# A change to a kernel

A Trainium2 kernel in raw Bass. Each change is traced through the code before it is run; then its result is given, and at the end why.

## The inputs

From the reference program:

~~~python
D_MODEL = 1024
BATCH = 1
SEQ = 256
DEPTH = 1
DEC_BATCH = 1
DEC_SEQ = 1024
PAST_LEN = 128
H_RET = 4
DK_RET = 128
DV_RET = 128
RET_CHUNK = 128
H_HG = 4
DK_HG = 128
DV_HG = 128
HG_CHUNK = 64
N_EXPERTS = 16
CAPACITY_FACTOR = 2
D_EXPERT = 2048
ROPE_BASE = 10000.0
NORM_EPS = 1e-6
RET_QK = H_RET * DK_RET
RET_V = H_RET * DV_RET
HG_K = H_HG * DK_HG
HG_V = H_HG * DV_HG
COL_SIZES = [RET_QK, RET_QK, RET_V, RET_V, HG_K, HG_V, HG_K, HG_K, HG_V, D_MODEL, D_MODEL]
D_IN = int(sum(COL_SIZES))
kernel_name = "hybrid_bidir_retention_hgrn2_ec_moe"
_drawn_inputs = setup_inputs
def setup_inputs(seed: int = 0) -> dict:
    key = jax.random.key(seed)
    ks = jax.random.split(key, 24)
    nrm = lambda k, shape, scale: jax.random.normal(k, shape, jnp.float32) * scale
    gain = lambda k, shape: 1.0 + 0.01 * jax.random.normal(k, shape, jnp.float32)
    L, D = DEPTH, D_MODEL
    return {
        "x_prompt": nrm(ks[0], (BATCH, SEQ, D), 1.0),
        "x_sample": nrm(ks[1], (DEC_BATCH, DEC_SEQ, D), 1.0),
        "c_prompt": nrm(ks[2], (BATCH, D), 1.0),
        "c_sample": nrm(ks[3], (DEC_BATCH, D), 1.0),
        "w_ada": nrm(ks[4], (L, D, 6 * D), 0.5 * D ** -0.5),
        "b_ada": nrm(ks[5], (L, 6 * D), 0.01),
        "g_pre1": gain(ks[6], (L, D)),
        "g_post1": gain(ks[7], (L, D)),
        "w_in": nrm(ks[8], (L, D, D_IN), D ** -0.5),
        "gn_ret": gain(ks[9], (L, RET_V)),
        "gn_hg": gain(ks[10], (L, HG_V)),
        "lb_logits": nrm(ks[11], (L + 1, HG_K), 0.5),
        "w_br_ret": nrm(ks[12], (L, RET_V, D), RET_V ** -0.5),
        "w_br_hg": nrm(ks[13], (L, HG_V, D), HG_V ** -0.5),
        "w_out": nrm(ks[14], (L, D, D), D ** -0.5),
        "g_pre2": gain(ks[15], (L, D)),
        "g_post2": gain(ks[16], (L, D)),
        "w_router": nrm(ks[17], (L, D, N_EXPERTS), D ** -0.5),
        "w_gate": nrm(ks[18], (L, N_EXPERTS, D, D_EXPERT), D ** -0.5),
        "w_up": nrm(ks[19], (L, N_EXPERTS, D, D_EXPERT), D ** -0.5),
        "w_down": nrm(ks[20], (L, N_EXPERTS, D_EXPERT, D), D_EXPERT ** -0.5),
    }
def setup_inputs(seed=0):
    import zlib
    import numpy as np
    out = dict(_drawn_inputs(seed))
    spreads = {}
    factors = {'g_pre1': 2.843,
     'g_post1': 3.163,
     'gn_ret': 6.272,
     'gn_hg': 5.029,
     'g_pre2': 2.682,
     'g_post2': 8.0}
    for name, (base, spread) in spreads.items():
        noise = np.random.default_rng([zlib.crc32(name.encode()), seed]).standard_normal(out[name].shape)
        drawn = base * np.exp(spread * noise) if base else spread * noise
        out[name] = __import__('jax').numpy.asarray(drawn.astype(out[name].dtype))
    for name, factor in factors.items():
        out[name] = (out[name] * factor).astype(out[name].dtype)
    return out
~~~

## The kernel

This version passes the check below. Parts that the changes do not touch are left out, as marked.

~~~python
from contextlib import ExitStack
import numpy as np
import concourse.bass as bass
from concourse import mybir
F32 = mybir.dt.float32
F32R = mybir.dt.float32r
U32 = mybir.dt.uint32
U8 = mybir.dt.uint8
ALU = mybir.AluOpType
ACT = mybir.ActivationFunctionType
AX_X = mybir.AxisListType.X
P = 128
D = 1024
KC = D // P
SEQS = (256, 1024)
NTOK = sum(SEQS)
NT = NTOK // P
# ... lines 18 to 27 left out
NE = 16
# ... lines 29 to 31 left out
BLKS = [(0, 512), (512, 512), (1024, 256)]
# ... lines 33 to 37 left out
def shape_constants():
# ... lines 39 to 55 left out
    masks = []
# ... lines 57 to 77 left out
def phase_modulation(nc, t):
    with ExitStack() as ctx:
        sb = lambda n, s, d=F32: ctx.enter_context(nc.sbuf_tensor(n, s, d))
        sems = []
        def sem(n):
            sems.append(ctx.enter_context(nc.semaphore("m_" + n)))
            return sems[-1]
        PER = 4
        PARTS = 3
        NJ = PARTS * PER
        QW = D // 4
        NW = 4
        NX = NT // 2
        COLS1 = 2 * PER
        x_sb = sb("x_sb", [P, NT, D])
# ... lines 93 to 97 left out
        bias = sb("bias", [P, PARTS, QW])
        mod = sb("mod", [P, PARTS, QW])
        post = sb("post", [P, QW])
        pre_cols = sb("pre_cols", [P, KC])
        lb_cols = sb("lb_cols", [P, 2, HEADS])
# ... lines 103 to 110 stand in the diff
        s_x = [sem(f"x{i}") for i in range(NX)]
        s_csilu, s_mod, s_modsb, s_col = sem("csilu"), sem("mod"), sem("modsb"), sem("col")
        s_cols, s_ss, s_var, s_rstd, s_xn = sem("cols"), sem("ss"), sem("var"), sem("rstd"), sem("xn")
# ... lines 114 to 120 stand in the diff
        def evacuate(eng, u):
            tl, hf = divmod(u, 2)
            g = TILE_GROUP[tl]
            eng.wait_ge(s_xt, u + 1)
            for c in range(4):
                cc = 4 * hf + c
                dst, src = t.hT[:, cc, tl * P:(tl + 1) * P], ps_x[u % 4][:, c * P:(c + 1) * P]
# ... lines 128 to 133 left out
        def tile_of(x, tl):
            return x[:, :, tl * P:(tl + 1) * P]
        blocks = ctx.enter_context(ExitStack())
        block = blocks.enter_context(nc.Block())
        @block.sync
        def _(sp):
            def load_w(j):
                if j >= NW:
                    sp.wait_ge(s_mod, j - NW + 1)
                sp.dma_start(w_ring[:, j % NW], w_ada[j // PER, j % PER]).then_inc(s_w[j % NW], 16)
# ... lines 144 to 153 stand in the diff
                o = 2 * i - FIRST_TILE[g]
                sp.dma_start(x_sb[:, 2 * i:2 * i + 2], rows[:, o:o + 2]).then_inc(s_x[i], 16)
# ... lines 156 to 183 stand in the diff
        def _(pe):
            def mod_rows(j):
                pe.wait_ge(s_w[j % NW], 16 * (j // NW + 1))
                v, i = divmod(j, PER)
                if i == 0 and v >= 2:
                    pe.wait_ge(s_modsb, v - 1)
                mm = ada_rows(pe, ps_mod[v % 2], c_pad, w_ring[:, j % NW], i)
                mm.then_inc(s_mod, 1)
            def columns():
                for v in range(2):
                    for h in range(2):
                        o = (2 * v + h) * P
                        mm = pe.transpose(ps_col[:, o:o + P], mod[:, v, h * P:(h + 1) * P], t.ident[:])
# ... lines 197 to 203 stand in the diff
                    cc = 4 * hf + c
                    mm = pe.transpose(ps_x[u % 4][:, c * P:(c + 1) * P], x_sb[:, tl, cc * P:(cc + 1) * P], t.ident[:])
                mm.then_inc(s_xt, 1)
            pe.wait_ge(s_csilu, 1)
            for j in range(COLS1):
                mod_rows(j)
# ... lines 210 to 220 stand in the diff
                act.dma_start(t.ident[:], t.c_ident).then_inc(s_small, 16)
                act.dma_start(pre_cols[:], t.g_pre1[0].rearrange("(c p) -> p c", p=P)).then_inc(s_small, 16)
# ... lines 223 to 227 left out
                for r in range(2):
                    act.dma_start(bias[r:P:32], t.b_ada[0][0:PARTS * D].rearrange("(v g x) -> g v x", g=4, x=QW)).then_inc(s_bias, 16)
                    act.dma_start(post[r:P:32], t.g_post1[0].rearrange("(g x) -> g x", x=QW)).then_inc(s_small, 16)
# ... lines 231 to 235 left out
            def squares(i):
                act.wait_ge(s_x[i], 16)
                for tl in (2 * i, 2 * i + 1):
                    act.drain()
                    act.activation(square[:, 0:D], x_sb[:, tl], ACT.Square,
                                   accum_out=ssum[:, tl:tl + 1]).then_inc(s_ss, 1)
            def root(i):
                act.wait_ge(s_var, i + 1)
                act.activation(ssum[:, 2 * i:2 * i + 2], ssum[:, 2 * i:2 * i + 2], ACT.Sqrt).then_inc(s_rstd, 1)
            def high(tl):
                act.wait_ge(s_xact, tl + 1)
                act.wait_ge(s_xdve, tl + 1)
# ... lines 248 to 270 stand in the diff
            pool.memset(c_pad[:], 0.0)
            pool.memset(bias[:], 0.0)
            pool.memset(post[:], 0.0)
            pool.drain()
            pool.sem_inc(s_zero, 1)
            for tl in range(1, NT, 2):
# ... lines 277 to 284 stand in the diff
                dve.wait_ge(s_lb, 2)
                dve.tensor_copy(t.head_cols[:, :, 0], lb_low[:])
# ... lines 287 to 289 left out
            def rows(v):
                dve.wait_ge(s_mod, PER * (v + 1))
                dve.tensor_tensor(mod[:, v], ps_mod[v % 2][:, 0:QW], bias[:, v], ALU.add).then_inc(s_modsb, 1)
            def scale_shift(scale, shift):
                dve.wait_ge(s_col, 1)
                for r in range(2):
                    sh, sc = (ps_col[:, 2 * P * x:2 * P * (x + 1)].rearrange("p (h g r) -> p g h r", h=2, g=4)[:, :, :, r]
# ... lines 297 to 302 left out
                dve.sem_inc(s_cols, 1)
            def gate_row(v):
                dve.drain()
                dve.tensor_tensor(post[:], mod[:, v], post[:], ALU.mult).then_inc(s_rows, 1)
            def norm(i):
                v = ssum[:, 2 * i:2 * i + 2]
                dve.wait_ge(s_ss, 2 * i + 2)
                dve.tensor_scalar(v, v, 1.0 / D, EPS, ALU.mult, ALU.add)
                dve.drain()
                dve.reciprocal(v, v).then_inc(s_var, 1)
# ... lines 313 to 353 stand in the diff
        psum = lambda n: ctx.enter_context(nc.psum_tensor(n, [P, 512], F32))
        t.head_sems = []
        def sem(n):
            t.head_sems.append(ctx.enter_context(nc.semaphore("h_" + n)))
            return t.head_sems[-1]
        rot, masks, leaves, ones = t.rot, t.masks, t.leaves, t.ones
        w_raw, w_low, w_high = t.w_raw, t.w_low, t.w_high
        h_high, h_low = t.h_high, t.h_low
# ... lines 362 to 386 left out
        rqdT = key_dec[:].rearrange("p d t x -> p d (t x)")
        tmp = rk_dec[:].rearrange("p d t x -> p (d t x)")[:, 0:512]
# ... lines 389 to 395 stand in the diff
        s_w = [sem(f"w{i}") for i in range(3)]
        s_high, s_low = sem("high"), sem("low")
        s_a, s_aact, s_adve = sem("a"), sem("aact"), sem("adve")
# ... lines 399 to 404 left out
        s_rec, s_sqrt, s_norm, s_out = sem("rec"), sem("sqrt"), sem("norm"), sem("out")
# ... lines 406 to 409 left out
        units = [(k, b) for k in ("ff", "fb", "q", "ih", "vr") for b in range(3)]
# ... lines 411 to 478 left out
        def bank_a(u):
            return ps_a[u % NA]
# ... lines 481 to 484 left out
        block = ctx.enter_context(nc.Block())
        @block.sync
        def _(sp):
            def load(n, k):
                before = former(n, k)
                if before is not None:
                    sp.wait_ge(s_a, unit_of(before[0], *last_unit[groups[before[1]]]) + 1)
                src = w_in[column_group[k], n] if n < HEADS else t.w_zv[first_gates[k][1]][first_gates[k][0]]
                sp.dma_start(w_raw[:, slot_of[k]], src).then_inc(s_w[slot_of[k]], 16)
# ... lines 494 to 499 stand in the diff
                sp.dma_start(ret_c[:], t.c_ret[n]).then_inc(s_in, 16)
# ... lines 501 to 506 left out
                for k in ("ff", "q", "fb"):
# ... lines 508 to 515 left out
        def _(pe):
            def project(n, kind, b):
                u = unit_of(n, kind, b)
                bank = bank_a(u)
                if u >= NA:
                    evacuated(pe, u - NA)
# ... lines 522 to 537 left out
                mm.then_inc(s_a, 1)
# ... lines 539 to 615 left out
            def outputs(n, mixer, pr, values, qd, st):
                for g in range(3):
# ... lines 618 to 620 left out
                    for x in range(m):
# ... lines 622 to 628 left out
                        for k, (lhs, rhs) in enumerate(ops):
                            mm = pe.matmul(bank_s(n, su)[:, x * P:(x + 1) * P], lhs, rhs,
# ... lines 631 to 643 stand in the diff
                    project(n, "q", b)
                project(n, "ih", 0)
# ... lines 646 to 648 left out
                project(n, "ih", 1)
                turn_values(n, "ih", 0)
                scores(n, 2)
                project(n, "ih", 2)
                turn_values(n, "ih", 1)
                project(n, "vr", 0)
                turn_values(n, "ih", 2)
                scores(n, 3)
                project(n, "vr", 1)
                turn_values(n, "vr", 0)
                scores(n, 4)
                project(n, "vr", 2)
                turn_values(n, "vr", 1)
                project(n, "qk", 0)
                turn_values(n, "vr", 2)
                scores(n, 5)
                project(n, "qk", 1)
# ... lines 666 to 703 left out
        def _(act):
            def high(n, k):
# ... lines 706 to 708 left out
                act.activation(w_high[:, s], w_raw[:, s], ACT.Copy).then_inc(s_high, 1)
            def forget(n, d, b):
                u = unit_of(n, "fb" if d else "ff", b)
                o, m = BLKS[b]
                act.wait_ge(s_a, u + 1)
# ... lines 714 to 721 left out
            def keep_values(n, kind, b):
                u = unit_of(n, kind, b)
                o, m = BLKS[b]
                act.wait_ge(s_a, u + 1)
# ... lines 726 to 738 left out
            def gate(n, kind, b):
                u = unit_of(n, kind, b)
                o, m = BLKS[b]
                act.wait_ge(s_a, u + 1)
# ... lines 743 to 792 left out
            def root(n, mixer):
                act.wait_ge(s_rec, 2 * n + mixer + 1)
                act.activation(rstd[:, mixer], rstd[:, mixer], ACT.Sqrt).then_inc(s_sqrt, 1)
            act.sem_inc(s_high, 1)
# ... lines 797 to 866 left out
            for b, (o, m) in enumerate(BLKS):
                u = unit_of(HEADS, "ff", b)
                act.wait_ge(s_a, u + 1)
# ... lines 870 to 872 left out
        def _(pool):
            for n in range(HEADS):
                for tl in range(NT):
                    x, p = tl % 2, tl // 2
                    pool.wait_ge(s_rm, n * NT + tl + 1)
                    if p >= 1:
                        pool.wait_ge(s_kd, 2 * (n * NT + tl - 1))
                        pool.wait_ge(s_t, turned(n, "qk", p - 1) + 1)
                    mc, ms = (m12[:, k].rearrange("p (a h x) -> p a h x", a=2, h=2) for k in range(2))
                    o = qk[:, x].rearrange("p a (h x) -> p a h x", h=2)
                    pool.tensor_tensor(o[:, :, 0], mc[:, :, 0], ms[:, :, 1], ALU.subtract)
                    pool.tensor_tensor(o[:, :, 1], ms[:, :, 0], mc[:, :, 1], ALU.add).then_inc(s_rot, 1)
        @block.vector
        def _(dve):
# ... lines 887 to 906 left out
            def keep_queries(n, b):
                u = unit_of(n, "q", b)
                o, m = BLKS[b]
                dve.wait_ge(s_a, u + 1)
# ... lines 911 to 913 left out
            def sub(n, i):
# ... lines 915 to 941 left out
                dve.sem_inc(s_sub, 1)
            def mul(n, i):
# ... lines 944 to 962 left out
                dve.sem_inc(s_mul, 1)
# ... lines 964 to 981 left out
            def spread(n):
# ... lines 983 to 985 left out
                dve.sem_inc(s_prob, 1)
            def rotate(n, p, x):
                u = unit_of(n, "qk", p)
                tl = 2 * p + x
                dve.wait_ge(s_a, u + 1)
# ... lines 991 to 1000 left out
                dve.sem_inc(s_rm, 1)
            def chain(n, su0, st, decay, between={}):
                for k in range(4):
# ... lines 1004 to 1016 left out
                    dve.sem_inc(s_sfree, 1)
                    if k in between:
                        rotate(n, *between[k])
                dve.sem_inc(s_state, 1)
# ... lines 1021 to 1026 left out
            def ret_probs(n):
# ... lines 1028 to 1034 left out
                dve.sem_inc(s_prob, 1)
# ... lines 1036 to 1065 left out
            def gate_outputs(n, mixer):
# ... lines 1067 to 1076 left out
                dve.sem_inc(s_out, 1)
            dve.sem_inc(s_low, 1)
            for k in ("fb", "q"):
                low(0, k)
                dve.sem_inc(s_low, 1)
            for n in range(HEADS):
                if n >= 1:
                    gate_outputs(n - 1, 0)
                    low(n, "fb")
                    dve.sem_inc(s_low, 1)
                    gate_outputs(n - 1, 1)
                    low(n, "q")
                    dve.sem_inc(s_low, 1)
# ... lines 1090 to 1092 left out
                dve.sem_inc(s_low, 1)
# ... lines 1094 to 1106 left out
                dve.sem_inc(s_low, 2)
# ... lines 1108 to 1115 left out
                dve.sem_inc(s_low, 1)
# ... lines 1117 to 1134 left out
                dve.sem_inc(s_low, 1)
# ... lines 1136 to 1141 left out
                dve.sem_inc(s_low, 1)
# ... lines 1143 to 1146 left out
                dve.sem_inc(s_low, 1)
# ... lines 1148 to 1154 left out
def split_products(pe, out, w_high, w_low, x_high, x_low, start, stop):
    pe.matmul(out, w_high, x_high, start=start, stop=False)
    pe.matmul(out, w_high, x_low, start=False, stop=False)
    return pe.matmul(out, w_low, x_high, start=False, stop=stop)
# ... lines 1159 to 1161 left out
def phase_branch_gates(nc, t):
    with ExitStack() as ctx:
        sb = lambda n, s, d=F32: ctx.enter_context(nc.sbuf_tensor(n, s, d))
        sem = lambda n: ctx.enter_context(nc.semaphore("z_" + n))
        w_raw, w_low, w_high = t.w_raw, t.w_low, t.w_high
# ... lines 1167 to 1174 left out
        QW = D // 4
# ... lines 1176 to 1179 left out
        ps_mod, ps_col = (ctx.enter_context(nc.psum_tensor(n, [P, 512], F32)) for n in ("ps_zm", "ps_zc"))
        s_wa = [sem(f"wa{i}") for i in range(2)]
        s_zero, s_pad, s_vec, s_ada, s_rows, s_col = (sem(n) for n in ("zero", "pad", "vec", "ada", "rows", "col"))
        w_ada = t.w_ada[0].rearrange("(p k) (v n) -> v k p n", k=KC, v=6)
        block = ctx.enter_context(nc.Block())
        @block.sync
        def _(sp):
            def load_a(j):
                if j >= 2:
                    sp.wait_ge(s_ada, j - 1)
                sp.dma_start(w_a[:, j % 2], w_ada[3 + j // KC, j % KC]).then_inc(s_wa[j % 2], 16)
# ... lines 1191 to 1202 left out
            for r in range(2):
                sp.dma_start(bias[r:P:32], t.b_ada[0][3 * D:5 * D].rearrange("(v g x) -> g v x", g=4, x=QW)).then_inc(s_vec, 16)
            with nc.allow_non_contiguous_dma(reason="a vector into columns, once"):
                sp.dma_start(pre_cols[:], t.g_pre2[0].rearrange("(c p) -> p c", p=P)).then_inc(s_vec, 16)
            load_a(0)
            load_a(1)
            for s in t.head_sems:
                sp.sem_clear(s)
# ... lines 1211 to 1220 stand in the diff
        @block.gpsimd
        def _(pool):
            pool.memset(c_pad[:], 0.0)
            pool.memset(bias[:], 0.0)
            pool.drain()
            pool.sem_inc(s_zero, 1)
        @block.tensor
        def _(pe):
            def ada(j):
                pe.wait_ge(s_wa[j % 2], 16 * (j // 2 + 1))
                if j == KC:
                    pe.wait_ge(s_rows, 1)
                k = j % KC
                for g in range(4):
                    mm = pe.matmul(ps_mod[32 * g:32 * g + 32, 0:QW], c_pad[:, k], w_a[:, j % 2, g * QW:(g + 1) * QW],
                                   start=(k == 0), stop=(k == KC - 1), tile_position=(0, 32 * g))
                mm.then_inc(s_ada, 1)
            def columns():
                pe.wait_ge(s_rows, 2)
                for v in range(2):
                    for h in range(2):
                        o = (2 * v + h) * P
                        mm = pe.transpose(ps_col[:, o:o + P], mod[:, v, h * P:(h + 1) * P], t.ident[:])
                mm.then_inc(s_col, 1)
            for k in range(1, NG):
# ... lines 1246 to 1248 left out
                for b, (o, m) in enumerate(BLKS):
                    u = 3 * (k - 1) + b
                    if u >= NB:
                        pe.wait_ge(s_sig, u - NB + 1)
                    for c in range(KC):
# ... lines 1254 to 1264 stand in the diff
            def high(k):
                s = SLOT[k % 3]
                if k >= 3:
                    act.wait_ge(s_w[k % 3], 16 * ((k - 3) // 3 + 1))
                act.activation(w_high[:, s], w_raw[:, s], ACT.Copy).then_inc(s_high, 1)
# ... lines 1270 to 1272 left out
            for k in range(1, NG):
                for b, (o, m) in enumerate(BLKS):
# ... lines 1275 to 1282 left out
        def _(dve):
            def rows(v):
                dve.wait_ge(s_ada, KC * (v + 1))
                dve.tensor_tensor(mod[:, v], ps_mod[:, 0:QW], bias[:, v], ALU.add).then_inc(s_rows, 1)
            def scale_shift():
                dve.wait_ge(s_col, 1)
                for r in range(2):
                    sh, sc = (ps_col[:, 2 * P * x:2 * P * (x + 1)].rearrange("p (h g r) -> p g h r", h=2, g=4)[:, :, :, r]
# ... lines 1291 to 1294 left out
                                             op0=ALU.add, op1=ALU.mult)
            for k in range(2, NG):
# ... lines 1297 to 1309 stand in the diff
        sb = lambda n, s, d=F32: ctx.enter_context(nc.sbuf_tensor(n, s, d))
        sem = lambda n: ctx.enter_context(nc.semaphore("g_" + n))
# ... lines 1312 to 1316 left out
        ps = [[ctx.enter_context(nc.psum_tensor(f"ps_g{i}{k}", [P, 512], F32)) for k in range(2)] for i in range(2)]
# ... lines 1318 to 1320 left out
        block = ctx.enter_context(nc.Block())
        @block.sync
        def _(sp):
            def load_sig(u):
                o, m = BLKS[u % 3]
# ... lines 1326 to 1333 left out
            sp.dma_start(t.gate1[:], t.gates_dram[0].unsqueeze(0).to_broadcast([P, 2, D])).then_inc(t.s_next, 16)
# ... lines 1335 to 1342 left out
        def _(pe):
            for u in range(NU):
                n, b = divmod(u, 3)
                o, m = BLKS[b]
                if u >= 2:
                    pe.wait_ge(s_free, u - 1)
                if b == 0:
                    pe.wait_ge(s_blow, n + 1)
                for z in range(2):
                    if n == 0:
                        pe.wait_ge(s_ylow, 2 * b + z + 1)
                    for c in range(HEADS):
                        mm = split_products(pe, ps[u % 2][z][:, 0:m], t.w_br_high[:, n % 2, z, c], t.w_br_low[:, n % 2, z, c],
                                            t.yT_high[:, 1 - z, c, o:o + m], t.yT_low[:, 1 - z, c, o:o + m],
                                            c == 0, c == HEADS - 1)
                mm.then_inc(s_mm, 1)
        @block.scalar
        def _(act):
            def rows_high(b, z):
                o, m = BLKS[b]
                act.activation(t.yT_high[:, 1 - z, :, o:o + m], t.yT[:, 1 - z, :, o:o + m], ACT.Copy).then_inc(s_yhigh, 1)
            def branch_high(o):
                if o % 2 == 0:
                    act.wait_ge(t.s_branch, 64 + 32 * (o // 2))
                else:
                    act.wait_ge(t.s_branch1, 32 * (o // 2 + 1))
                act.activation(t.w_br_high[:, o % 2], t.w_br[:, o % 2], ACT.Copy).then_inc(s_bhigh, 1)
            branch_high(0)
            for b in range(3):
                for z in range(2):
                    rows_high(b, z)
            for o in range(1, KC):
                branch_high(o)
        @block.vector
        def _(dve):
            def rows_low(b, z):
                o, m = BLKS[b]
                dve.wait_ge(s_yhigh, 2 * b + z + 1)
                dve.tensor_tensor(t.yT_low[:, 1 - z, :, o:o + m], t.yT[:, 1 - z, :, o:o + m], t.yT_high[:, 1 - z, :, o:o + m],
                                  ALU.subtract).then_inc(s_ylow, 1)
            def branch_low(o):
                dve.wait_ge(s_bhigh, o + 1)
                dve.tensor_tensor(t.w_br_low[:, o % 2], t.w_br[:, o % 2], t.w_br_high[:, o % 2], ALU.subtract).then_inc(s_blow, 1)
            def parts(u):
# ... lines 1387 to 1395 left out
                dve.sem_inc(s_part, 1)
# ... lines 1397 to 1410 left out
        def _(pool):
            for u in range(NU):
                o, m = BLKS[u % 3]
                pool.wait_ge(s_part, u + 1)
                pool.tensor_tensor(t.mergedT[:, u // 3, o:o + m], part[:, u % 2, 0, 0:m],
                                   part[:, u % 2, 1, 0:m], ALU.add).then_inc(s_add, 1)
def phase_residual(nc, t):
    with ExitStack() as ctx:
        sb = lambda n, s, d=F32: ctx.enter_context(nc.sbuf_tensor(n, s, d))
        sem = lambda n: ctx.enter_context(nc.semaphore("r_" + n))
        psum = lambda n: ctx.enter_context(nc.psum_tensor(n, [P, 512], F32))
# ... lines 1422 to 1442 left out
        def rows(tl):
            g = TILE_GROUP[tl]
            o = (tl - FIRST_TILE[g]) * P
            return xs[g][o:o + P]
        block = ctx.enter_context(nc.Block())
        @block.sync
        def _(sp):
            for tl in range(2):
                sp.dma_start(x[:, tl], rows(tl)).then_inc(s_x[tl], 16)
# ... lines 1452 to 1454 left out
            for tl in range(NT):
                if 2 <= tl + 2 < NT:
                    if tl >= 1:
                        sp.wait_ge(s["x1"], tl)
                    sp.dma_start(x[:, (tl + 2) % 3], rows(tl + 2)).then_inc(s_x[(tl + 2) % 3], 16)
# ... lines 1460 to 1471 left out
        def _(pool):
            pool.memset(zero[:], 0.0).then_inc(s["zero"], 1)
            for tl in range(NT):
                pool.wait_ge(s["scaled"], tl + 1)
                pool.wait_ge(s_x[tl % 3], 16 * (tl // 3 + 1))
                pool.tensor_tensor(x1[:, tl % 3], x1[:, tl % 3], x[:, tl % 3], ALU.add).then_inc(s["x1"], 1)
# ... lines 1478 to 1528 left out
        def _(act):
            def squares(tl):
                act.wait_ge(s["o"], tl + 1)
                for hf in range(2):
                    ins = act.activation(junk[:, hf * 512:(hf + 1) * 512], ps_o[tl % 2][hf][:], ACT.Square,
                                         accum_out=ss[:, 0, tl, hf:hf + 1])
                ins.then_inc(s["ss"], 1)
                act.wait_ge(s["var"], tl + 1)
                act.activation(std[:, 0, tl:tl + 1], var[:, 0, tl:tl + 1], ACT.Sqrt).then_inc(s["std"], 1)
            def norm(tl):
                act.wait_ge(s["x1"], tl + 1)
                act.drain()
                act.activation(junk[:], x1[:, tl % 3], ACT.Square, accum_out=ss[:, 1, tl, 0:1]).then_inc(s["ss2"], 1)
                act.wait_ge(s["var2"], tl + 1)
                act.activation(std[:, 1, tl:tl + 1], var[:, 1, tl:tl + 1], ACT.Sqrt)
                act.drain()
                if tl >= 2:
                    act.wait_ge(s_nd[tl % 2], 16 * (tl // 2))
                    act.wait_ge(s["t"], 2 * (tl - 1))
                act.activation(normed[:, tl % 2], x1[:, tl % 3], ACT.Identity, scale=std[:, 1, tl:tl + 1]).then_inc(s["n"], 1)
# ... lines 1549 to 1579 left out
        def _(dve):
            def split(tl):
# ... lines 1582 to 1588 left out
                dve.tensor_tensor(m_low[:, tl % 2], raw, cut[:, tl % 2], ALU.subtract).then_inc(s["mlow"], 1)
# ... lines 1590 to 1598 left out
            def scaled(tl):
# ... lines 1600 to 1610 left out
                dve.sem_inc(s["scaled"], 1)
# ... lines 1612 to 1625 left out
            for c in range(KC):
                dve.wait_ge(s["wohigh"], c + 1)
                dve.tensor_tensor(t.w_out_low[:, c], t.w_out_raw[:, c], t.w_out_high[:, c], ALU.subtract).then_inc(s["wolow"], 1)
# ... lines 1629 to 1667 left out
SPLIT = 4
# ... lines 1669 to 1679 left out
def phase_choice(nc, t):
    with ExitStack() as ctx:
        sb = lambda n, s, d=F32: ctx.enter_context(nc.sbuf_tensor(n, s, d))
        sem = lambda n: ctx.enter_context(nc.semaphore("c_" + n))
        CS, CP = CAPS[1], CAPS[0]
# ... lines 1685 to 1695 left out
        first = sb("first", [P, NE])
# ... lines 1697 to 1700 left out
        PER, QW = 4, D // 4
        w_a = sb("w_ada_c", [P, PER, 2, D])
        c_pad = sb("c_pad_c", [P, KC, 32])
        bias, post, row = (sb(n, [P, QW]) for n in ("bias_c", "post_c", "row_c"))
        s_wa = [sem(f"wa{i}") for i in range(PER)]
        s_zero, s_pad, s_rows, s_m, s_mc, s_gate, s_gstore = (sem(n) for n in ("zero", "pad", "rows", "m", "mc", "gate", "gstore"))
        w_ada = t.w_ada[0][:, 5 * D:6 * D].rearrange("(p i k) n -> i p k n", i=PER, k=2)
        s_a, s_flip, s_f, s_t, s_cols, s_b = (sem(n) for n in ("a", "flip", "f", "t", "cols", "b"))
        block = ctx.enter_context(nc.Block())
# ... lines 1710 to 1732 left out
        def _(act):
            act.wait_ge(s_zero, 1)
            act.activation(c_pad[:, :, 0:2], t.c_silu[:], ACT.Copy).then_inc(s_pad, 1)
            act.wait_ge(s_m, 1)
            act.activation(row[:], ps_m[:, 0:QW], ACT.Copy).then_inc(s_mc, 1)
        @block.gpsimd
        def _(pool):
            pool.memset(c_pad[:], 0.0)
            pool.memset(bias[:], 0.0)
            pool.memset(post[:], 0.0)
            pool.drain()
            pool.sem_inc(s_zero, 1)
            pool.wait_ge(s_rows, 64)
            pool.wait_ge(s_mc, 1)
            pool.tensor_tensor(row[:], row[:], bias[:], ALU.add)
            pool.drain()
            pool.tensor_tensor(row[:], row[:], post[:], ALU.mult).then_inc(s_gate, 1)
# ... lines 1750 to 1808 left out
def phase_experts(nc, t):
    CS, CP = CAPS[1], CAPS[0]
    with ExitStack() as ctx:
        sb = lambda n, s, d=F32: ctx.enter_context(nc.sbuf_tensor(n, s, d))
        sem = lambda n: ctx.enter_context(nc.semaphore("e_" + n))
        psum = lambda n: ctx.enter_context(nc.psum_tensor(n, [P, 512], F32))
        w_high, w_low = (sb(n, [P, SPLIT, 2048], F32R) for n in ("we_high", "we_low"))
# ... lines 1816 to 1818 left out
        xp = sb("xp", [P, 2, KC, CP])
# ... lines 1820 to 1827 left out
        ps_h, ps_x = psum("ps_eh"), psum("ps_ex")
# ... lines 1829 to 1832 left out
        s_rows, s_xt, s_xev, s_xh, s_xl = sem("rows"), sem("xt"), sem("xev"), sem("xh"), sem("xl")
        s_oact, s_odve, s_oprompt = sem("oact"), sem("odve"), sem("oprompt")
        s_add, s_stored, s_last = sem("add"), sem("stored"), sem("last")
# ... lines 1836 to 1841 left out
        block = ctx.enter_context(nc.Block())
        @block.sync
        def _(sp):
            sp.dma_start(t.gate2[:], t.gates_dram[1].unsqueeze(0).to_broadcast([P, 2, D])).then_inc(s_last, 16)
            for s in range(RAW, NPW):
                kind, b, i = PIECES_W[s - RAW]
                sp.wait_ge(s_low, s - RAW + 1)
                sp.wait_ge(s_pg if kind == "gu" else s_pd, b + 1)
                load_piece(sp, t, s)
            sp.wait_ge(s_pg, NBLK)
            sp.dma_start(t.x1_sb, t.x1_dram.rearrange("(t p) d -> p t d", p=P)).then_inc(s_last, 16)
            sp.wait_ge(s_last, 32)
# ... lines 1854 to 1885 left out
        def _(pe):
            def turn_x(e, r):
                n = 3 * e + r
                if r == 0:
                    pe.wait_ge(s_rows, 32 * (e + 1))
# ... lines 1891 to 1987 left out
        def _(act):
            def high(s):
# ... lines 1990 to 1992 left out
                act.activation(w_high[:, s % SPLIT], t.ring[:, s % RAW], ACT.Copy).then_inc(s_high, 1)
# ... lines 1994 to 2035 left out
        def _(dve):
            def low(s):
                dve.wait_ge(s_high, s + 1)
                dve.tensor_tensor(w_low[:, s % SPLIT], t.ring[:, s % RAW], w_high[:, s % SPLIT], ALU.subtract).then_inc(s_low, 1)
            def hidden_low(b):
# ... lines 2041 to 2043 left out
                dve.tensor_tensor(hT_low[:], ps_h[:].rearrange("p (k n) -> p k n", k=4), hT_high[:], ALU.subtract).then_inc(s_htl, 1)
# ... lines 2045 to 2056 left out
            def x_low(e, r):
                if r < 2:
                    dve.wait_ge(s_xh, 2 * e + r + 1)
                    dve.tensor_tensor(xs_low[:, e % 2, 4 * r:4 * r + 4], xs[:], xs_high[:, e % 2, 4 * r:4 * r + 4],
                                      ALU.subtract).then_inc(s_xl, 1)
# ... lines 2062 to 2099 left out
def phase_output(nc, t):
    with ExitStack() as ctx:
        sb = lambda n, s, d=F32: ctx.enter_context(nc.sbuf_tensor(n, s, d))
        sem = lambda n: ctx.enter_context(nc.semaphore("o_" + n))
# ... lines 2104 to 2110 left out
        block = ctx.enter_context(nc.Block())
        @block.sync
        def _(sp):
            for k in range(NT // 2):
                sl = slice(2 * k, 2 * k + 2)
                sp.dma_start(moe[:, sl], t.moe_dram.rearrange("(t p) d -> p t d", p=P)[:, sl]).then_inc(t.s_ring[k], 16)
            for tl in range(NT):
                g = TILE_GROUP[tl]
                o = (tl - FIRST_TILE[g]) * P
                sp.wait_ge(s_y, tl + 1)
                sp.dma_start(outs[g][o:o + P], x1[:, tl]).then_inc(s_st, 16)
            sp.wait_ge(s_st, 16 * NT)
        @block.scalar
        def _(act):
            def root(tl):
                act.wait_ge(s_var, tl + 1)
                act.activation(ss[:, tl:tl + 1], ss[:, tl:tl + 1], ACT.Sqrt).then_inc(s_std, 1)
            for tl in range(NT):
                act.wait_ge(t.s_ring[tl // 2], pieces[tl // 2] + 16)
                act.drain()
                act.activation(junk[:], moe[:, tl], ACT.Square, accum_out=ss[:, tl:tl + 1]).then_inc(s_ss, 1)
                if tl >= 1:
                    root(tl - 1)
            root(NT - 1)
# ... lines 2135 to 2157 left out
def build_program(nc, ins, outs):
# ... lines 2159 to 2168 left out
    t.gates_dram = scratch("gates_dram", (2, 2, D))
# ... lines 2170 to 2177 left out
    with ExitStack() as ctx:
# ... lines 2179 to 2184 left out
        with ExitStack() as mix:
            with ExitStack() as later:
                t.mergedT = later.enter_context(nc.sbuf_tensor("mergedT", [P, KC, NTOK], F32))
                with nc.sbuf_tensor("w_out_raw", [P, KC, D], F32) as t.w_out_raw:
# ... lines 2189 to 2191 left out
            t.h_high = mix.enter_context(nc.sbuf_tensor("h_high", [P, KC, NTOK], F32R))
            with nc.sbuf_tensor("hT", [P, KC, NTOK], F32) as t.hT:
                pass
            t.h_low = mix.enter_context(nc.sbuf_tensor("h_low", [P, KC, NTOK], F32R))
            with ExitStack() as later:
                t.w_br_high = later.enter_context(nc.sbuf_tensor("w_br_high", [P, 2, 2, HEADS, P], F32R))
                t.part = later.enter_context(nc.sbuf_tensor("part", [P, 2, 2, 512], F32))
            with ExitStack() as later:
                t.cut = later.enter_context(nc.sbuf_tensor("cut_m", [P, 2, KC, P], F32))
                t.m_high, t.m_low = (later.enter_context(nc.sbuf_tensor(n, [P, 2, KC, P], F32R)) for n in ("m_high", "m_low"))
            with nc.sbuf_tensor("w_raw", [P, 3, KC, P], F32) as t.w_raw:
                pass
            t.w_low = mix.enter_context(nc.sbuf_tensor("w_low", [P, 3, KC, P], F32R))
            t.w_high = mix.enter_context(nc.sbuf_tensor("w_high", [P, 3, KC, P], F32R))
            ZA = NCOLG * HEADS * P
            t.w_zv = t.w_in[0][:, ZA:ZA + 2 * D].rearrange("(c p) (z o x) -> z o p c x", p=P, z=2, o=KC)
            with ExitStack() as heads:
                hsb = lambda n, s, d=F32: heads.enter_context(nc.sbuf_tensor(n, s, d))
                with nc.sbuf_tensor("square", [P, D], F32) as t.square:
                    pass
                t.rot = hsb("rot", [P, SEQS[1] // P, 2, 64])
# ... lines 2213 to 2220 stand in the diff
            t.w_r = mix.enter_context(nc.sbuf_tensor("w_r", [P, KC, NE], F32))
            t.s_branch = mix.enter_context(nc.semaphore("branch"))
            t.s_branch1 = mix.enter_context(nc.semaphore("branch1"))
            t.s_next = mix.enter_context(nc.semaphore("next"))
            with ExitStack() as branch:
                with nc.sbuf_tensor("w_br", [P, 2, 2, HEADS, P], F32) as t.w_br:
# ... lines 2227 to 2261 left out
~~~

## The check

Each version is built for the chip and then run in the instruction-level simulator with its race detector on. The run must end, and the outputs must be finite and agree with the reference within bounds. A version can fail by a data race, a semaphore race, a deadlock, NaN or inf, wrong values, a read of memory that it has not written, or a refusal by the build. The simulator fills memory that was never written with NaN and refuses most reads of bytes that still belong to an earlier tile. The race detector takes semaphore waits and drains, with what follows from them, as order. Queue order serves between TensorE's matmuls and transposes, except in the row-tile case below; on another engine it does not order a compute instruction's write after an earlier compute instruction's read, whatever the distance. It also counts as data races, when nothing orders them, two engines on one PSUM bank and 32-partition quadrant, reads included; two matmuls from different row tiles of one tiling mode into one bank and quadrant; and two Pool instructions in which different Q7 cores both read or both write the same 16 partitions, the cores being counted from each operand's start partition. A wait on an engine's compute instruction covers its earlier compute instructions. Most reads of SBUF or PSUM bytes last written under another tensor's name are refused, padding included.

## Change 1, to the kernel above

~~~diff
--- before.py
+++ after.py
@@ -103,8 +103,8 @@
         lb_diff = sb("lb_diff", [P, HEADS])
         lb_low = sb("lb_low", [P, HEADS])
         gn_cols = sb("gn_cols", [P, 2, HEADS])
-        ps_mod = [ctx.enter_context(nc.psum_tensor(f"ps_mod{i}", [P, 512], F32)) for i in range(2)]
-        ps_col = ctx.enter_context(nc.psum_tensor("ps_col", [P, 512], F32))
+        ps_both = ctx.enter_context(nc.psum_tensor("ps_mod", [P, 512], F32))
+        ps_mod = [ps_both[:, QW * i:QW * (i + 1)] for i in range(2)]
         ps_x = [ctx.enter_context(nc.psum_tensor(f"ps_x{i}", [P, 512], F32)) for i in range(4)]
         s_c, s_bias, s_small, s_masks = sem("c"), sem("bias"), sem("small"), sem("masks")
         s_w = [sem(f"w{i}") for i in range(NW)]
@@ -114,7 +114,8 @@
         s_xt, s_xact, s_xdve = sem("xt"), sem("xact"), sem("xdve")
         s_hh, s_zero = sem("hh"), sem("zero")
         s_rows, s_lb, s_gstore, s_head = sem("rows"), sem("lb"), sem("gstore"), sem("head")
-        s_whigh, s_first = sem("whigh"), sem("first")
+        s_whigh, s_first, s_xp, s_hl = sem("whigh"), sem("first"), sem("xp"), sem("hl")
+        ps_col = ps_x[3]
         NSMALL = 8
         w_ada = t.w_ada[0].rearrange("(p i k) (v n) -> v i p k n", i=PER, k=2, v=6)
         w_in = t.w_in[0][:, 0:NCOLG * HEADS * P].rearrange("(c p) (g h x) -> g h p c x", p=P, g=NCOLG, h=HEADS)
@@ -144,10 +145,6 @@
             with nc.allow_non_contiguous_dma(reason="vectors into columns, once"):
                 for g, c in enumerate((t.c_prompt, t.c_sample)):
                     sp.dma_start(c_raw[:, :, g], c[0].rearrange("(p k) -> p k", k=KC)).then_inc(s_c, 16)
-                load_w(0)
-                load_w(1)
-                load_w(2)
-                load_w(3)
             def load_x(i):
                 g = TILE_GROUP[2 * i]
                 rows = (t.x_prompt, t.x_sample)[g][0].rearrange("(t p) d -> p t d", p=P)
@@ -156,28 +153,27 @@
             def load_head(k):
                 sp.dma_start(t.w_raw[:, k], w_in[(FF, FB, QH)[k], 0]).then_inc(s_head if k else s_first, 16)
             load_x(0)
-            load_w(4)
-            load_w(5)
+            load_w(0)
             load_x(1)
+            load_w(1)
+            load_x(2)
+            load_w(2)
+            load_x(3)
+            load_w(3)
+            load_x(4)
             load_head(0)
-            load_w(6)
-            load_w(7)
-            for i in range(2, NX):
-                load_x(i)
-            load_w(8)
+            for j in range(4, NJ):
+                load_w(j)
             load_head(1)
-            load_w(9)
             load_head(2)
-            load_w(10)
-            load_w(11)
-            sp.wait_ge(s_rows, 1)
-            for r in range(2):
-                sp.dma_start(t.gates_dram[0][r].rearrange("(g x) -> g x", x=QW), post[r:P:32]).then_inc(s_gstore, 16)
             sp.dma_start(t.leaves[:], t.c_leaves).then_inc(s_head, 16)
             sp.wait_ge(s_ss, NT)
             sp.dma_start(t.rot[:], t.c_rot).then_inc(s_head, 16)
             sp.wait_ge(s_xt, 2)
             sp.dma_start(x_sb[:, 0, 0:3 * 32].rearrange("p (m x) -> p m x", x=32), t.c_masks).then_inc(s_masks, 16)
+            sp.wait_ge(s_rows, 1)
+            for r in range(2):
+                sp.dma_start(t.gates_dram[0][r].rearrange("(g x) -> g x", x=QW), post[r:P:32]).then_inc(s_gstore, 16)
             sp.wait_ge(s_gstore, 32)
             sp.wait_ge(s_head, 16 * (2 + 2))
         @block.tensor
@@ -197,7 +193,9 @@
                 mm.then_inc(s_col, 1)
             def turn(u):
                 tl, hf = divmod(u, 2)
-                pe.wait_ge(s_xn, tl + 1)
+                pe.wait_ge(s_xp if tl % 2 else s_xn, tl // 2 + 1)
+                if u == 3:
+                    pe.wait_ge(s_cols, 1)
                 if u >= 4:
                     pe.wait_ge(s_xact if u % 2 == 0 else s_xdve, (u - 4) // 2 + 1)
                 for c in range(4):
@@ -210,11 +208,21 @@
             pe.wait_ge(s_small, 16 * NSMALL)
             pe.wait_ge(s_modsb, 2)
             columns()
+            def project(b):
+                o, m = BLKS[b]
+                pe.wait_ge(s_hl, (o + m) // P)
+                for c in range(KC):
+                    split_products(pe, t.ps_a[b][:, 0:m], t.w_high[:, 0, c], t.w_low[:, 0, c],
+                                   t.h_high[:, c, o:o + m], t.h_low[:, c, o:o + m], c == 0, c == KC - 1)
             for tl in range(NT):
                 turn(2 * tl)
                 turn(2 * tl + 1)
-                if tl >= NT - PER:
-                    mod_rows(COLS1 + tl - (NT - PER))
+                if 2 <= tl < 2 + PER:
+                    mod_rows(COLS1 + tl - 2)
+                if tl == 6:
+                    project(0)
+            project(1)
+            project(2)
         @block.scalar
         def _(act):
             with nc.allow_non_contiguous_dma(reason="vectors into columns, once"):
@@ -248,23 +256,18 @@
                 act.activation(tile_of(t.h_high, tl), tile_of(t.hT, tl), ACT.Copy).then_inc(s_hh, 1)
             act.wait_ge(s_lb, 1)
             act.activation(lb_low[:], lb_diff[:], ACT.Sigmoid).then_inc(s_lb, 1)
-            squares(0)
-            root(0)
+            for i in range(NX):
+                squares(i)
+                if i >= 1:
+                    root(i - 1)
+            root(NX - 1)
             act.wait_ge(s_first, 16)
             act.activation(t.w_high[:, 0], t.w_raw[:, 0], ACT.Copy).then_inc(s_whigh, 1)
-            squares(1)
-            root(1)
             act.wait_ge(s_cols, 1)
             for tl in range(NT):
                 evacuate(act, 2 * tl)
                 if tl >= 1:
                     high(tl - 1)
-                i = tl // 2 + 2
-                if i < NX:
-                    if tl % 2 == 0:
-                        squares(i)
-                    else:
-                        root(i)
             high(NT - 1)
         @block.gpsimd
         def _(pool):
@@ -277,8 +280,7 @@
                 pool.wait_ge(s_rstd, tl // 2 + 1)
                 pool.tensor_scalar(x_sb[:, tl], x_sb[:, tl], ssum[:, tl:tl + 1], None, ALU.mult)
                 pool.drain()
-                pool.wait_ge(s_xn, tl)
-                pool.sem_inc(s_xn, 1)
+                pool.sem_inc(s_xp, 1)
         @block.vector
         def _(dve):
             def head_columns():
@@ -313,41 +315,35 @@
                 dve.wait_ge(s_rstd, i + 1)
                 dve.tensor_scalar(x_sb[:, 2 * i], x_sb[:, 2 * i], ssum[:, 2 * i:2 * i + 1], None, ALU.mult)
                 dve.drain()
-                if i >= 1:
-                    dve.wait_ge(s_xn, 2 * i)
                 dve.sem_inc(s_xn, 1)
             dve.memset(t.ones[:], 1.0)
             dve.wait_ge(s_bias, 32)
             def low(tl):
                 dve.wait_ge(s_hh, tl + 1)
-                dve.tensor_tensor(tile_of(t.h_low, tl), tile_of(t.hT, tl), tile_of(t.h_high, tl), ALU.subtract)
+                dve.tensor_tensor(tile_of(t.h_low, tl), tile_of(t.hT, tl), tile_of(t.h_high, tl), ALU.subtract).then_inc(s_hl, 1)
             dve.wait_ge(s_small, 16 * NSMALL)
             dve.tensor_sub(lb_diff[:], lb_cols[:, 0], lb_cols[:, 1]).then_inc(s_lb, 1)
-            rows(0)
             head_columns()
-            norm(0)
+            for i in range(NX):
+                norm(i)
             dve.wait_ge(s_whigh, 1)
             dve.tensor_tensor(t.w_low[:, 0], t.w_raw[:, 0], t.w_high[:, 0], ALU.subtract)
-            norm(1)
+            dve.drain()
+            rows(0)
             rows(1)
             scale_shift(t.scale1[:], t.shift1[:])
             for tl in range(NT):
                 evacuate(dve, 2 * tl + 1)
                 if tl >= 1:
                     low(tl - 1)
-                if tl % 2 == 1 and tl // 2 + 2 < NX:
-                    norm(tl // 2 + 2)
-            rows(2)
-            gate_row(2)
+                if tl == 8:
+                    rows(2)
+                    gate_row(2)
+                    dve.wait_ge(s_masks, 16)
+                    dve.tensor_copy(t.masks[:], x_sb[:, 0, 0:3 * 32].rearrange("p (m x) -> p m x", x=32))
             low(NT - 1)
-            dve.wait_ge(s_masks, 16)
-            dve.tensor_copy(t.masks[:], x_sb[:, 0, 0:3 * 32].rearrange("p (m x) -> p m x", x=32))
         blocks.close()
-        with nc.Block() as block:
-            @block.sync
-            def _(sp):
-                for s in sems:
-                    sp.sem_clear(s)
+        t.first_sems = sems
 def phase_heads(nc, t):
     with ExitStack() as ctx:
         sb = lambda n, s, d=F32: ctx.enter_context(nc.sbuf_tensor(n, s, d))
@@ -389,7 +385,7 @@
         vT = {"ih": rqkT[:, 0], "vr": rqkT[:, 1]}
         ysb = rqkT[:].rearrange("p m (t x) -> p m t x", x=P)
         NA, NS = 3, 3
-        ps_a = [psum(f"ps_a{i}") for i in range(NA)]
+        ps_a = t.ps_a
         ps_s = [psum(f"ps_s{i}") for i in range(NS)]
         ps_t = [psum(f"ps_t{i}") for i in range(2)]
         s_in, s_store = sem("in"), sem("store")
@@ -494,6 +490,8 @@
             def store(n, m):
                 sp.wait_ge(s_out, 2 * n + m + 1)
                 sp.dma_start(t.yT_dram[m, n], gated_of[n % 2][:, 1 - m]).then_inc(s_store, 16)
+            for s in t.first_sems:
+                sp.sem_clear(s)
             for n in range(HEADS):
                 if n >= 1:
                     sp.wait_ge(s_state, 2 * n)
@@ -631,13 +629,14 @@
                                            start=(k == 0), stop=(k == len(ops) - 1))
                     mm.then_inc(s_y, 1)
             for n in range(HEADS):
-                project(n, "ff", 0)
                 if n >= 1:
+                    project(n, "ff", 0)
                     turn_outputs(n - 1, 0)
-                project(n, "ff", 1)
-                if n >= 1:
+                    project(n, "ff", 1)
                     turn_outputs(n - 1, 1)
-                project(n, "ff", 2)
+                    project(n, "ff", 2)
+                else:
+                    pe.sem_inc(s_a, 3)
                 for b in range(3):
                     project(n, "fb", b)
                 for b in range(3):
@@ -1211,10 +1210,9 @@
             for k in range(1, NG):
                 if k + 3 < NG:
                     load(k + 3)
-                if k <= KC:
-                    for j in (2 * k, 2 * k + 1):
-                        if j < 2 * KC:
-                            load_a(j)
+                if 3 <= k < 3 + KC - 1:
+                    load_a(2 * k - 4)
+                    load_a(2 * k - 3)
                 store(k)
             for i in range(3):
                 sp.wait_ge(s_store[i], 16 * len([k for k in range(1, NG) if k % 3 == i]))
@@ -1254,11 +1252,11 @@
                         mm = split_products(pe, ps[u % NB][:, 0:m], w_high[:, s, c], w_low[:, s, c],
                                             t.h_high[:, c, o:o + m], t.h_low[:, c, o:o + m], c == 0, c == KC - 1)
                     mm.then_inc(s_mm, 1)
-                    if k == 1 and b == 0:
+                    if k == 3 and b == 0:
                         pe.wait_ge(s_pad, 1)
-                    if k <= KC and b != 1:
-                        ada(2 * (k - 1) + b // 2)
-                    if k == KC + 2 and b == 0:
+                    if 3 <= k < 3 + KC and b != 1:
+                        ada(2 * (k - 3) + b // 2)
+                    if k == KC + 4 and b == 0:
                         columns()
         @block.scalar
         def _(act):
@@ -1297,13 +1295,12 @@
                 s = SLOT[k % 3]
                 dve.wait_ge(s_high, k - 1)
                 dve.tensor_tensor(w_low[:, s], w_raw[:, s], w_high[:, s], ALU.subtract).then_inc(s_low, 1)
-                if k == 2:
+                if k == KC // 2 + 4:
                     dve.wait_ge(s_vec, 48)
-                if k == KC // 2 + 2:
                     rows(0)
-                if k == KC + 2:
+                if k == KC + 4:
                     rows(1)
-                if k == KC + 4:
+                if k == KC + 6:
                     scale_shift()
 def phase_merge(nc, t):
     with ExitStack() as ctx:
@@ -2213,8 +2210,10 @@
                 t.masks = hsb("masks", [P, 3, 32], U8)
                 t.leaves = hsb("leaves", [P, 2, 32])
                 t.ones = hsb("ones", [P, P])
-                phase_modulation(nc, t)
-                phase_heads(nc, t)
+                with ExitStack() as banks:
+                    t.ps_a = [banks.enter_context(nc.psum_tensor(f"ps_a{i}", [P, 512], F32)) for i in range(3)]
+                    phase_modulation(nc, t)
+                    phase_heads(nc, t)
             with nc.sbuf_tensor("yT", [P, 2, HEADS, NTOK], F32) as t.yT:
                 pass
             t.yT_low = mix.enter_context(nc.sbuf_tensor("yT_low", [P, 2, HEADS, NTOK], F32R))
~~~

### Trace

1. Hunks in order.
 - PSUM: `ps_mod` becomes two 256-column halves of one bank `ps_both`; `ps_col` becomes an alias of `ps_x[3]`. New semaphores `s_xp`, `s_hl`.
 - SP: load order changed; the gates store moves behind the masks load.
 - PE: `turn` waits on `s_xp` or `s_xn`, and `u == 3` waits `s_cols`; `project(b)` writes `t.ps_a[b]`; `mod_rows(8..11)` move to tl 2..5.
 - ACT: all squares and roots come first. Pool increments `s_xp`. DVE: all norms first, `rows(0)` and `rows(1)` after them, `rows(2)` at tl 8.
 - Clears of the first semaphores move into phase_heads. Heads takes `t.ps_a`, and n=0 "ff" becomes `pe.sem_inc(s_a, 3)`.
 - Branch gates: ada work shifted by two gates. build_program: `t.ps_a` is allocated around both phases.

2. Bank count. Modulation holds 3 `ps_a`, 1 `ps_both` and 4 `ps_x`, which is 8. Heads holds 3+3+2 = 8. Both fit exactly.

3. `ps_both`, flags. `ada_rows` runs for j=0..3 into columns 0..255 and for j=4..7 into 256..511. Its body is left out. The first matmul of v=1, if it carries start, clears the bank's bits in the quadrants it writes. By then the v=0 group has had its last matmul, and clearing touches bits, not data. v=2 (j=8) starts after v=1 is complete. Values survive this.

4. `ps_both`, who touches the bank concurrently? PE: `if i == 0 and v >= 2: pe.wait_ge(s_modsb, v - 1)`. For j=4, v=1 and i=0, so no wait on DVE; only `pe.wait_ge(s_w[0], 32)`. DVE: `rows(0)` waits `s_mod >= 4` and reads `ps_mod[0][:, 0:QW]`, that is columns 0..255 of the same bank, over all 128 partitions. PE's j=4..7 write columns 256..511 of that bank, with `mod_rows` covering the row groups that `bias[r:P:32]` places in every quadrant.

5. Could something else order `rows(0)` against j=4..7?
 - DVE before `rows(0)`: `s_bias`, `s_small`, `s_lb`, `s_ss`, `s_rstd`, `s_whigh`. These come from DMA and ACT. ACT's own prior waits are `s_zero`, `s_c`, `s_x`, `s_var`, `s_lb`, `s_first`; none follows from PE having issued j=7. So `rows(0)` knows only `s_mod >= 4`.
 - The other direction: PE j=4 needs w(4), which SP issues after `sp.wait_ge(s_mod, 1)`. SP before it waits on nothing from DVE's `rows(0)`. The first PE wait on DVE's result is `pe.wait_ge(s_modsb, 2)`, after j=7.
 Neither order exists. The Trainium skill's page "PSUM — Partial Sum Buffer" says that a TensorE write and a VectorE read in one bank and quadrant collide even on disjoint columns. In the version before, v=0 and v=1 were in separate banks, so the missing wait for v=1 was harmless. Here nothing orders the read against four groups of writes.

6. `rows(1)` waits `s_mod >= 8`; PE's next write to the bank is j=8, behind `s_modsb >= 2` before `columns()`. That pair is ordered. `rows(2)` waits 12, the last write. Only `rows(0)` is exposed.

7. `ps_col` over `ps_x[3]`. PE writes the columns, DVE's `scale_shift` reads after `s_col`, and `turn(3)` waits `s_cols` 1. Turns 0, 1 and 2 use banks 0, 1 and 2. The alias closes at `if u == 3: pe.wait_ge(s_cols, 1)`. Whether a drain stands before `dve.sem_inc(s_cols, 1)` is in left-out lines.

8. `turn` counts. tl=0: `s_xn` 1 from norm(0). tl=1: `s_xp` 1 from Pool. tl=9: `s_xp` 5, Pool's fifth. Each semaphore has one incrementing engine, with a drain before it.

9. Deadlock check. ACT runs squares(0), squares(1), root(0); root(0) needs `s_var` 1 from norm(0), and DVE reaches it after `s_lb` 2, which ACT gave earlier. root(4) needs norm(4), which needs `s_ss` 10. Then ACT copies `w_high`, DVE passes `s_whigh`, and `rows(0)` and `rows(1)` go through. SP's load_w(4..11) wait on `s_mod` 1..8; PE reaches 8 without DVE, and w(8..11) serve tl 2..5. At tl=8 DVE waits `s_mod` 12 and `s_masks`; SP loads the masks after `s_xt` 2 and before its `s_rows` wait, so there is no cycle.

10. `project`. Block 0 needs `s_hl` 4, i.e. low(3), done in DVE's tl=4 trip with turn 9 finished; PE asks after turn 13. Blocks 1 and 2 ask for 8 and 10, and low(9) is last. low(tl) follows `s_hh`, and `w_low` precedes it on DVE with a drain, so operands are written under `h_high`, `h_low`, `w_high` and `w_low`. `t.ps_a` keeps its name into heads, where `s_a` 3 releases units 0 to 2.

11. Late clears. `t.first_sems` handles are released at the end of modulation and cleared by SP in heads. Whether heads receives the same numbers depends on the allocator, which no printed line shows; no finding rests on it.

12. Branch gates. At k=3 load_a(2) waits `s_ada` 1, given by ada(0) in PE's k=3 b=0; load_a(3) waits 2, given at b=2. At k=9 loads 14 and 15 come for ada at k=10. ada(8) at k=7 waits `s_rows` 1, from DVE's k=8 trip, after `s_ada` 8 from k=6. columns at k=12 waits rows(1), also at DVE k=12, after `s_ada` 16. The shift is by two throughout, and `s_vec` is waited before rows(0).

13. Weighing. The one firm fault is `rows(0)` reading `ps_both` while nothing orders PE's j=4..7 writes to the same bank and quadrants. The semaphore graph leaves it open on every schedule, and it arises in the first phase. The late clears are an unseen risk ranked below. The forecast is a data race of the PSUM bank kind.

Verdict before the run: it fails with a data race (chance of passing: 6 in 100).

### Result

The version failed with a data race.

~~~text
PsumBankConflict: PSUM bank conflict (core 0): DVE READ(ps_mod) and the earlier PE WRITE(ps_mod) both use PSUM bank 3, partitions 0-31, and nothing orders them: the earlier instruction is PE instruction #61 and engine DVE is only synchronized with PE instructions through #32.
Prior Instruction I-163 :  PE Matmult out=[dt.float32@ps_mod_set+256:[[512, 32], [1, 256]]] in=[dt.float32@w_ring_set+7168:[[8192, 128], [1, 256]], dt.float32@c_pad_set+224:[[256, 128], [1, 32]]] start_tensor_calc=False stop_tensor_calc=True tile_size=(128, 32) tile_position=(0, 0) 
Current Instruction I-622 : DVE TensorTensor wait:S[m_mod]>=4 out=[dt.float32@mod_set:[[768, 128], [1, 256]]] in=[dt.float32@ps_mod_set:[[512, 128], [1, 256]], dt.float32@bias_set:[[768, 128], [1, 256]]] op=AluOpType.add  update:S[m_modsb]++1
~~~

## Trying a fix

Trace steps 4 and 5 found this: Matmult I-163, PE #61, writes columns 256 onward of `ps_mod`, while DVE's I-622 is `rows(0)`, waiting only `S[m_mod]>=4`, synchronized through PE #32. The first read must wait for 8; `rows(1)` and `rows(2)` already wait enough.

~~~diff
--- before.py
+++ after.py
@@ -291,5 +291,5 @@
                 dve.tensor_copy(t.head_cols[:, :, 3], gn_cols[:, 1])
             def rows(v):
-                dve.wait_ge(s_mod, PER * (v + 1))
+                dve.wait_ge(s_mod, PER * max(v + 1, 2))
                 dve.tensor_tensor(mod[:, v], ps_mod[v % 2][:, 0:QW], bias[:, v], ALU.add).then_inc(s_modsb, 1)
             def scale_shift(scale, shift):
~~~

With the count 8, `rows(0)` follows j=7, and PE's next write to the bank, j=8, stands behind `s_modsb` 2. PE reaches 8 without DVE, since the weight loads wait only on `s_mod`, so no cycle forms. `rows(2)` keeps 12. The remaining risk is a fault the first one hid: the late clears of the first semaphores, or the projections that end without an increment. The clears follow the pattern of `t.head_sems`, which weighs for a pass. Chance of passing: 82 in 100.

The patched version passed the check.

The run confirms that the wait for 8 closes the conflict on `ps_mod`, and that the late clears and the projections without an increment pass in this combination; none was tested alone, and the patched version was not run on a chip. The patch cures the fault. It gives up the overlap of `rows(0)` with j=4..7. A wait on `s_modsb` 1 in PE before j=4 would also order the pair; that was not run.

## Why change 1 failed

The deciding rule stands on the Trainium skill's PSUM page and in the check: two engines may not use one bank and quadrant at once, disjoint columns included. The kernel before the change had two banks, so v=1 needed no wait. A chip is exposed too: an overlap raises `PSUM_COLLISION` and mostly gives wrong read data. How often they would overlap is not run.

The trace in hindsight. Steps 4 and 5 decided it, and they hold.

Step 3 rested on the left-out body of `ada_rows`, and step 7 on the left-out lines before `dve.sem_inc(s_cols, 1)`. Step 11 left the late clears open. The patched version keeps the shared bank `ps_both`, the `ps_col` alias, the late clears, the `s_xp` counts, the early `project` and the shifted ada work, so the simulator accepts them together; on a chip they are not run.

To carry over. When PSUM tensors are packed into one bank, check every access by one engine against every access by another engine to that bank in the same quadrant, whichever columns they use. An order that the separate banks made unnecessary becomes required, in either direction: here the read of v=0 must come before j=4, which the condition `v >= 2` leaves without a wait, or after j=7, as in the patch.
